# A change to a kernel

A Trainium2 kernel in raw Bass. Each change is traced through the code before it is run; then its result is given, and at the end why.

## The inputs

From the reference program:

~~~python
D_MODEL = 1024
BATCH = 1
SEQ = 1024
DEPTH = 1
CHUNK = 64
D_MIX = D_MODEL
D_A = D_MIX // 2
H_A = 4
C_A = D_A // H_A
MIX_BLOCK = 128
D_B = D_MIX - D_A
HEAD_DIM = 64
H_B = D_B // HEAD_DIM
KV_B = 2
GQA = H_B // KV_B
WINDOW = 128
WIN_CHUNKS = WINDOW // CHUNK
N_BUCKETS = 32
MAX_DISTANCE = 128
IN_WIDTH = 2 * D_A + D_B + 2 * KV_B * HEAD_DIM
D_FF = -(-8 * D_MODEL // (3 * 256)) * 256
EPS = 1e-6
NEG = -1e30
kernel_name = "hybrid_sgu_swa_sink_t5_trunk"
_drawn_inputs = setup_inputs
def setup_inputs(seed: int = 0) -> dict:
    key = jax.random.key(seed)
    ks = jax.random.split(key, 18)
    f32 = jnp.float32
    nrm = lambda k, shape, s: jax.random.normal(k, shape, f32) * s
    return {
        "x": nrm(ks[0], (BATCH, SEQ, D_MODEL), 1.0),
        "mix_norm_g": 1.0 + nrm(ks[1], (DEPTH, D_MODEL), 0.05),
        "w_in": nrm(ks[2], (DEPTH, D_MODEL, IN_WIDTH), D_MODEL ** -0.5),
        "sgu_ln_g": 1.0 + nrm(ks[3], (DEPTH, D_A), 0.05),
        "sgu_ln_b": nrm(ks[4], (DEPTH, D_A), 0.02),
        "sgu_w": nrm(ks[5], (DEPTH, H_A, MIX_BLOCK, MIX_BLOCK), MIX_BLOCK ** -0.5),
        "sgu_b": 1.0 + nrm(ks[6], (DEPTH, H_A, MIX_BLOCK), 0.1),
        "sinks": nrm(ks[7], (DEPTH, H_B), 0.5),
        "rel_bias": nrm(ks[8], (N_BUCKETS, H_B), 0.5),
        "group_norm_g": 1.0 + nrm(ks[9], (DEPTH, D_MIX), 0.05),
        "w_out": nrm(ks[10], (DEPTH, D_MIX, D_MODEL), D_MIX ** -0.5),
        "ffn_norm_g": 1.0 + nrm(ks[11], (DEPTH, D_MODEL), 0.05),
        "w_gate": nrm(ks[12], (DEPTH, D_MODEL, D_FF), D_MODEL ** -0.5),
        "w_up": nrm(ks[13], (DEPTH, D_MODEL, D_FF), D_MODEL ** -0.5),
        "w_down": nrm(ks[14], (DEPTH, D_FF, D_MODEL), D_FF ** -0.5),
        "final_norm_g": 1.0 + nrm(ks[15], (D_MODEL,), 0.05),
    }
def setup_inputs(seed=0):
    import zlib
    import numpy as np
    out = dict(_drawn_inputs(seed))
    spreads = {}
    factors = {'sgu_ln_g': 11.454, 'sgu_ln_b': 27.865, 'sinks': 46.696, 'sgu_b': 3.105}
    for name, (base, spread) in spreads.items():
        noise = np.random.default_rng([zlib.crc32(name.encode()), seed]).standard_normal(out[name].shape)
        drawn = base * np.exp(spread * noise) if base else spread * noise
        out[name] = __import__('jax').numpy.asarray(drawn.astype(out[name].dtype))
    for name, factor in factors.items():
        out[name] = (out[name] * factor).astype(out[name].dtype)
    return out
~~~

## The kernel

This version passes the check below. Parts that the changes do not touch are left out, as marked.

~~~python
import concourse.bass as bass
from concourse import mybir
from contextlib import ExitStack
def bucket_runs(chunk, window, n_buckets, max_distance):
    nb = n_buckets // 2
    exact = nb // 2
    assert max_distance == exact * 2 ** ((nb - exact) // 2)
    def bucket(rel):
        n = abs(rel)
        far = n if n < exact else min(exact + (n * n // (exact * exact)).bit_length() - 1, nb - 1)
        return (nb if rel > 0 else 0) + far
    runs = []
    for at, rel in enumerate(range(1 - window, chunk)):
# ... lines 14 to 18 left out
def hybrid_trunk_layer(nc, x, xT, mix_gT, w_in, sgu_ln_g, sgu_ln_b, sgu_w, sgu_b, sinks, rel_bias,
# ... lines 20 to 22 left out
    P = 128
    ROWS, D = x.shape
# ... lines 25 to 27 left out
    HA = sgu_w.shape[0]
# ... lines 29 to 41 left out
    C = 512
    HT = T // 2
    assert T == 8 and K == 8 and HA == 4 and G == 4 and D == 2 * C and DA == C
    BASE = -(-(nc.sbuf_usable_end - nc.sbuf_bytes_remaining) // 64) * 64
    def at(name, kb, shape, dtype=F32):
        n = 4
        for s in shape[1:]:
            n *= s
        offset = BASE + int(kb * 1024)
        assert offset + n <= nc.sbuf_usable_end, name
        return nc.alloc_sbuf_tensor_at(name, shape, dtype, offset=offset)
# ... lines 53 to 71 left out
    sgu_wT, Bc = at("sgu_wT", 202, [P, HA, P]), at("Bc", 204, [P, HA, P])
    NV = K + 2 * HA
    vecs, ones = at("vecs", 206, [NV, P]), at("ones", 206.5, [P, P])
    PR = ("P1", "P2", "P6", "P5", "P7", "P3", "P4")
    D_AT = {"D2": (64, 72, 176), "D1": (80, 88, 88), "D3": (0, 16, 16), "D4": (32, 48, 48)}
# ... lines 77 to 80 left out
    GP, U, V = at("GP", 168, [P, 4, C]), at("U", 40, [P, 4, C]), at("V", 56, [P, 4, C])
    W = [at("W0", 190, [P, C]), at("W1", 30, [P, C])]
    s1 = [at(f"s1_{i}", 112 + 2 * i, [P, 4, P]) for i in range(4)]
    s2 = [at(f"s2_{i}", 120 + 2 * i, [P, 4, P]) for i in range(4)]
    stg = [at(f"stg{i}", 160 + 2 * i, [P, 4, P]) for i in range(4)]
    stg_x = [at(f"stg_x{k}", 160 + 2 * k, [P, C]) for k in range(4)]
    wA_hi = [at(f"wA_hi{i}", 96 + 4 * i, [P, 4, P], F32R) for i in range(4)]
    wA_raw = [at(f"wA_raw{i}", 98 + 4 * i, [P, 4, P]) for i in range(4)]
    wA_lo = [at(f"wA_lo{i}", 98 + 4 * i, [P, 4, P], F32R) for i in range(4)]
# ... lines 90 to 97 stand in the diff
    S = at("S", 16, [P, KV, 2, 2, WIN])
    pT = at("pT", 8, [P, 2, C])
    yb = [at(f"yb{s}", a, [P, 2, G, P], F32R) for s, a in enumerate((12, 20))]
    yb_raw = at("yb_raw", 24, [P, G, P])
    yb_sq, yb_sum4 = at("yb_sq", 184, [P, G, P]), at("yb_sum4", 206, [P, P])
# ... lines 103 to 109 stand in the diff
    x2_sq_last = at("x2_sq_last", 16, [P, D])
    QT = HT
    B11 = at("B11", 128, [P, QT, 2, 4, P], F32R)
# ... lines 113 to 119 left out
    COMBO_HI.update(B11=B11[:, :, 0], B21=B21[:, :, 0])
    COMBO_LO.update(B11=B11[:, :, 1], B21=B21[:, :, 1])
# ... lines 122 to 133 left out
    WQ = C // 2
# ... lines 135 to 165 left out
    x2_dram = nc.dram_tensor("x2_rows", [T, P, D], F32, kind="Internal")
    a_dram = {n: nc.dram_tensor(f"act_{n}", [IT, P, C], F32, kind="Internal") for n in ("A11", "A12", "A22", "S1", "S2", "S3", "S4")}
    wT_dram = nc.dram_tensor("w_down_T", [IT, 4, P, C], F32, kind="Internal")
    xt = x.rearrange("(t p) d -> t p d", p=P)
    assert tuple(xT.shape) == (2, K, P, C) and tuple(mix_gT.shape) == (P, K)
# ... lines 171 to 177 left out
    ITEMS = ["k", "v"]
    UNITS = [(c, h) for c in ITEMS for h in range(2)]
    IN_A = {"P1": (0, 0), "P2": (0, 1), "P7": (1, 0), "P3": (0, 1), "P4": (1, 1)}
# ... lines 181 to 202 stand in the diff
        return 4 * ADDED.index(p) + i + 1
    def corner_at(p, i):
        return 4 + 4 * CORNERS.index(p) + CORNER_ORDER[p].index(i) + 1
# ... lines 206 to 209 left out
    IDX = {(p, m): 2 * n + m for n, p in enumerate(PR) for m in range(2)}
    NP = 2 * len(PR)
# ... lines 212 to 216 left out
    def out_at(r, n):
        return OUT.index((r, n)) + 1
    H2_BANK = {(r, kh): 7 for r in range(T) for kh in range(2)}
# ... lines 220 to 224 left out
    DOWN_BANK.update(P6=DOWN_BANK["P1"], P7=DOWN_BANK["P1"], P4=DOWN_BANK["P1"], P5=DOWN_BANK["P2"], P3=DOWN_BANK["P2"])
    DOWN_A = {"P1": "A11", "P2": "A12", "P3": "S4", "P4": "A22", "P5": "S1", "P6": "S2", "P7": "S3"}
    DOWN_T = {"P5": 1, "P6": 3, "P7": 0, "P4": 2}
# ... lines 228 to 238 left out
    def done_at(i, p, m):
        return IN_PRODUCTS + NP * i + IDX[p, m] + 1
    WARM = 15
    ROOT_BANK, MIX_BANK = (2, 7), (3, 4)
    STORES = [[slice(0, D)]] * (T - 1) + [[slice(0, C), slice(C, D)]]
    with ExitStack() as ctx:
        ps = ctx.enter_context(nc.psum_tensor("ps", [P, 8, C], F32))
        def sem(name):
            return ctx.enter_context(nc.semaphore(name))
        ident_set, ident_ready, consts_ready, zero_ready = (sem(n) for n in ("ident_set", "ident_ready", "consts_ready", "zero_ready"))
        wv0_in, rel_in, setup_in, ffng_in, fin_in = (
            sem(n) for n in ("wv0_in", "rel_in", "setup_in", "ffng_in", "fin_in"))
        bias_out, bias_in, rel_built = sem("bias_out"), sem("bias_in"), sem("rel_built")
        setup_T, gains_ready, wT_copied, wT_ready, rowsum_done, Bc_ready, sinks_ready = (
            sem(n) for n in ("setup_T", "gains_ready", "wT_copied", "wT_ready", "rowsum_done", "Bc_ready", "sinks_ready"))
        x_in = [sem(f"x_in{s}") for s in range(4)]
        x_sq, x_mse, x_rstd, rstd_T, roots_ready, hT_hi_ready, hT_ready = (
            sem(n) for n in ("x_sq", "x_mse", "x_rstd", "rstd_T", "roots_ready", "hT_hi_ready", "hT_ready"))
        block_in = [sem(f"block_in{k}") for k in range(K)]
        LOADED = [16 if k == 0 else 32 for k in range(K)]
        wv_hi_ready, wv_split = sem("wv_hi_ready"), sem("wv_split")
        va_done, v_ready, v_bn, v_stats, v_mse, v_rstd, vn_ready = (
            sem(n) for n in ("va_done", "v_ready", "v_bn", "v_stats", "v_mse", "v_rstd", "vn_ready"))
# ... lines 262 to 268 stand in the diff
        vwin_T, vwin_ready = sem("vwin_T"), sem("vwin_ready")
        logits_done, s_added, s_max, negm_ready, sinkd_ready, p_ready, sinke_ready, den_ready, rden_ready, pn_ready = (
            sem(n) for n in ("logits_done", "s_added", "s_max", "negm_ready", "sinkd_ready", "p_ready", "sinke_ready",
                             "den_ready", "rden_ready", "pn_ready"))
        p_T, pT_ready, pv_done, ybraw_ready, yb_hi_ready, yb_ready, yb_squared, yb_summed, yb_halved, yb_T, yb_totalled, msB_ready, rB_ready = (
            sem(n) for n in ("p_T", "pT_ready", "pv_done", "ybraw_ready", "yb_hi_ready", "yb_ready", "yb_squared", "yb_summed", "yb_halved", "yb_T", "yb_totalled",
                             "msB_ready", "rB_ready"))
        wo_hi_ready, wo_split = sem("wo_hi_ready"), sem("wo_split")
        x2_stored = [sem(f"x2_stored{s}") for s in range(3)]
        out_done, out_added, x2_sq, ms2_ready, rstd2_ready, x2n_ready, h2_T, h2_ready = (
            sem(n) for n in ("out_done", "out_added", "x2_sq", "ms2_ready", "rstd2_ready", "x2n_ready", "h2_T",
                             "h2_ready"))
        A11_in, A12_in, A2_in = ([sem(f"{n}_in{m}") for m in range(2)] for n in ("A11", "A12", "A2"))
        w_hi_ready, w_split, w_summed = sem("w_hi_ready"), sem("w_split"), sem("w_summed")
        T2_raw, T4_raw, combo_raw, combo_hi, combo_ready = (sem(n) for n in ("T2_raw", "T4_raw", "combo_raw", "combo_hi", "combo_ready"))
        prod_done, copied, c_summed, silu_done, a_ready, a_summed = (
            sem(n) for n in ("prod_done", "copied", "c_summed", "silu_done", "a_ready", "a_summed"))
        A11_out = [sem(f"A11_out{n}") for n in range(2)]
        A22_out, A12_S_out = sem("A22_out"), sem("A12_S_out")
        wd_in, wd_summed, wd_out = sem("wd_in"), sem("wd_summed"), sem("wd_out")
        y_in, step_hi, step_split, step_done, prod_out, y_added = (
            sem(n) for n in ("y_in", "step_hi", "step_split", "step_done", "prod_out", "y_added"))
        half_sq, half_mse = sem("half_sq"), sem("half_mse")
        x2n_half = sem("x2n_half")
# ... lines 293 to 295 left out
        def _(sp):
# ... lines 297 to 306 left out
            def in_block(dst, i, f, kh, done):
                c, ks = 2 * (i % 2) + f, slice(4 * kh, 4 * kh + 4)
                if i >= 2:
                    sp.dma_start(dst[:], w_in_k[:, ks, c * P:(c + 1) * P]).then_inc(done, 16)
                    return
                for g in range(KV):
                    col = 2 * DA + g * G * DH + c * DH
                    sp.dma_start(dst[:].rearrange("p k (g d) -> p k g d", g=KV)[:, :, g, :], w_in_k[:, ks, col:col + DH]).then_inc(done, 16)
            def woA_load(m):
                sp.dma_start(raw[m % 2][:], w_out[m * P:(m + 1) * P, :]).then_inc(raw_in[m % 2], 16)
# ... lines 317 to 356 left out
            sp.wait_ge(w_split, 2)
            for i in range(4):
                in_block(s1[i], i, 1, 0, slot_in[8 + i])
                in_block(stg[i], i, 1, 1, slot_in[8 + i])
            for i in range(4):
                sp.wait_ge(prod_done, 2 if i < 2 else 4)
                in_block(wB_raw[i], i, 0, 1, slot_in[4 + i])
            for k in range(4):
                sp.wait_ge(w_summed, k + 1)
                sp.dma_start(D_raw["D3"][:, k, :], xT[0, 4 + k]).then_inc(block_in[k], 16)
                sp.dma_start(stg_x[k][:], xT[0, k]).then_inc(block_in[k], 16)
# ... lines 368 to 405 stand in the diff
            def weights(i, block, m, extra=False):
                kh, f = {"A11": (0, 0), "A12": (1, 0), "A21": (0, 1), "A22": (1, 1)}[block]
                src = w_gu[m][:, 4 * kh:4 * kh + 4, (2 * i + f) * P:(2 * i + f + 1) * P]
                if extra:
                    sp.dma_start(A11x[m][:], src).then_inc(A12_in[m], 16)
                elif block == "A11":
                    if i:
                        sp.wait_ge(prod_done, done_at(i - 1, "P1", m))
                    sp.dma_start(w_r["P1", m][:], src).then_inc(A11_in[m], 16)
                elif block == "A12":
                    if i:
                        sp.wait_ge(prod_done, done_at(i - 1, "P2", m))
                    sp.dma_start(w_r["P2", m][:], src).then_inc(A12_in[m], 16)
                elif block == "A21":
                    if i:
                        sp.wait_ge(w_summed, summed_at(i - 1, "S3", m))
                    sp.dma_start(A21s[m][:], src).then_inc(A2_in[m], 16)
                else:
                    if i:
                        sp.wait_ge(w_split, split_at(i - 1, "P4", m))
                    sp.dma_start(A22s[m][:], src).then_inc(A2_in[m], 16)
# ... lines 427 to 471 left out
            def wd_load(n):
# ... lines 473 to 475 left out
                for f in range(2):
                    src = w_down_f[2 * i + f].rearrange("p (h n) -> p h n", h=2)[:, :, q * WQ:(q + 1) * WQ]
                    sp.dma_start(wd[:, 2 * f:2 * f + 2, :], src).then_inc(wd_in, 16)
            def wd_store(n):
                i, q = n // 2, n % 2
                sp.wait_ge(wd_summed, 4 * n + 4)
                dst = wT_dram.ap()[i].rearrange("t p n -> p t n")[:, :, q * WQ:(q + 1) * WQ]
                sp.dma_start(dst, wd[:]).then_inc(wd_out, 16)
            def step_load(s):
# ... lines 485 to 489 left out
                if p in DOWN_W:
                    f, h = DOWN_W[p]
                    src = w_down_f[2 * j + f][:, h * C:(h + 1) * C]
                else:
                    src = wT_dram.ap()[j, DOWN_T[p]]
# ... lines 495 to 564 left out
        def _(pool):
# ... lines 566 to 600 left out
            combine = nc.gpsimd.tensor_tensor
# ... lines 602 to 610 left out
            for i in range(4):
                pool.wait_ge(slot_in[i], 2 * BLOCK[i])
                pool.wait_ge(w_summed, i + 1)
                combine(s2[i][:], s1[i][:], s2[i][:], ALU.subtract).then_inc(w_summed, 1)
            for k in range(4):
                pool.wait_ge(d_scaled, D_SCALED["D3"] + 2 * k + 2)
                combine(D_raw["D3"][:, k], D_raw["D3"][:, k], stg_x[k][:], ALU.subtract).then_inc(d_summed, 1)
            for k in range(4):
                pool.wait_ge(d_scaled, D_SCALED["D4"] + k + 1)
                combine(D_raw["D4"][:, k], D_raw["D4"][:, k], D_raw["D2"][:, k], ALU.subtract).then_inc(d_summed, 1)
            def gate(g):
                h, half = GATES[g]
                if g == 0:
                    pool.wait_ge(ya_mixed, 2 * HA)
                pool.wait_ge(u_ready, g + 1)
                slot = vn[:, h, HT * half:HT * half + HT].rearrange("p t n -> p (t n)")
                combine(slot, slot, GATE_U[g], ALU.mult).then_inc(ya_gated, 1)
            def ya_sum(n):
                dst, src, squared = YA_SUMS[n]
                pool.wait_ge(ya_squared, squared)
                if n:
                    pool.wait_ge(ya_summed, n)
                combine(V[:, dst], V[:, dst], V[:, src], ALU.add).then_inc(ya_summed, 1)
            def rootA(half):
                cs = slice(HT * half, HT * half + HT)
                pool.wait_ge(ssqA_ready, half + 1)
                root(ssqA[:, cs], msA[:, cs], rA[:, cs], DA, msA_ready, rA_ready, half + 1)
# ... lines 638 to 650 stand in the diff
            ya_sum(1)
            gate(4)
            gate(5)
# ... lines 654 to 660 left out
            def w_sum(i, n, m):
                sub = nc.gpsimd.tensor_tensor
                if n == "S1":
# ... lines 664 to 666 left out
                    sub(w_r["P5", m][:], A21s[m][:], A22s[m][:], ALU.add).then_inc(w_summed, 1)
                elif n == "S2":
# ... lines 669 to 673 left out
                    pool.wait_ge(w_summed, summed_at(i, "S1", m))
# ... lines 675 to 760 left out
        def _(pe):
# ... lines 762 to 814 left out
            def unit(j):
                c, half = UNITS[j]
                pe.wait_ge(w_split, ITEMS.index(c) + 1)
                if j >= 2:
                    pe.wait_ge(c_out, j - 1)
# ... lines 820 to 824 left out
            IN_ROWS.update({p: (D_hi[n][:], D_lo[n][:]) for p, n in (("P6", "D2"), ("P5", "D1"), ("P7", "D3"), ("P4", "D4"))})
            def in_product(p, i):
                pe.wait_ge(w_split, in_split_at(p, i))
                if p == "P1":
                    if i < 2:
                        pe.wait_ge(c_out, 3 + i)
                    else:
                        pe.wait_ge(roots_ready, i - 1)
                elif p == "P2":
                    if i < 2:
                        pe.wait_ge(v_ready, T)
                    else:
                        pe.wait_ge(c_summed, added_at("P2", i - 2))
                elif p == "P6":
                    pe.wait_ge(combo_ready, 4)
                    pe.wait_ge(copied, copied_at("P1", i))
                elif p == "P5":
                    pe.wait_ge(combo_ready, 8)
                    if i < 2:
# ... lines 844 to 861 stand in the diff
                    last = split_mm(ps[:, in_bank(p, i), :], (hi[:, k], lo[:, k]), (rows[0][:, k], rows[1][:, k]), k == 0 and not onto, k == 3, onto)
                last.then_inc(prod_done, 1)
            def spatial(m):
                h, half = m // 2, m % 2
                pe.wait_ge(vn_ready, T)
                if m >= 2:
                    pe.wait_ge(ya_mixed, m - 1)
# ... lines 869 to 873 left out
            def ya_totals(half):
                slot, summed = YA_TOTAL_AT[half]
                pe.wait_ge(ya_summed, summed)
                if half == 0:
                    pe.wait_ge(c_out, corner_at("P4", 3))
                else:
                    pe.wait_ge(ssqA_ready, 1)
                for t in range(HT):
                    last = nc.tensor.transpose(ps[:, 7, t * P:(t + 1) * P], V[:, slot, t * P:(t + 1) * P], ident[:])
# ... lines 883 to 961 left out
            for i in IN_ORDER["P4"][:3]:
                in_product("P4", i)
            probs_T(0, 0)
            in_product("P4", IN_ORDER["P4"][3])
# ... lines 966 to 969 left out
            def out_unit(r, n):
# ... lines 971 to 974 left out
                else:
                    pe.wait_ge(c_out, corner_at("P4", u))
                if n < 2:
# ... lines 978 to 984 stand in the diff
                    pe.wait_ge(yb_ready, r + 1)
                    lhs = [yb[r % 2][:, hl] for hl in range(2)]
                    rhs = (woB_hi, woB_lo)
                cs = slice(h * C, (h + 1) * C)
                for k in range(4):
                    if n == 2 and r == 0:
                        pe.wait_ge(wo_split, HA + k + 1)
                    last = split_mm(ps[:, u % 3, :], (lhs[0][:, k, :], lhs[1][:, k, :]), (rhs[0][:, k, cs], rhs[1][:, k, cs]), k == 0, k == 3)
                last.then_inc(out_done, 1)
            def h2_transposed(r, kh):
                if r == T - 1 and kh == 0:
# ... lines 996 to 998 left out
                if r == T - 2 and kh:
                    pe.wait_ge(out_added, out_at(T - 2, 3))
                elif r == T - 1:
                    pe.wait_ge(out_added, out_at(T - 1, 2 + kh))
                elif r or kh:
                    pe.wait_ge(h2_ready, 2 * r + kh)
# ... lines 1005 to 1041 left out
            def product(i, p, m):
# ... lines 1043 to 1077 left out
                dst = ps[:, bank(i, p, m), :].rearrange("p (t n) -> p t n", n=P)
# ... lines 1079 to 1119 left out
        def _(act_e):
# ... lines 1121 to 1172 left out
            def in_weight_hi(p, i):
                if p == "P1":
                    act_e.wait_ge(slot_in[i], 2 * BLOCK[i])
                elif p == "P2":
                    act_e.wait_ge(slot_in[4 + i], BLOCK[i])
                    act_e.wait_ge(prod_done, 2 if i < 2 else 4)
                elif p == "P6":
                    act_e.wait_ge(w_summed, 4 + i + 1)
                    act_e.wait_ge(prod_done, in_at("P1", i))
# ... lines 1182 to 1197 stand in the diff
                    act_e.wait_ge(d_summed, k + 1)
                else:
                    act_e.wait_ge(block_in[k if n == "D3" else 4 + k], LOADED[k if n == "D3" else 4 + k] + {"D2": 32, "D3": 80, "D4": 48}[n])
# ... lines 1201 to 1204 left out
            def d_to_hi(n, k):
                if n == "D1":
                    act_e.wait_ge(d_scaled, D_SCALED["D1"] + k + 1)
                else:
                    act_e.wait_ge(d_summed, 4 + k + 1 if n == "D2" else 8 + k + 1 if n == "D3" else 12 + k + 1)
                actv(D_hi[n][:, k], D_raw[n][:, k], ACT.Copy).then_inc(combo_hi, 1)
            def product_copy(p, i):
                act_e.wait_ge(prod_done, in_at(p, i))
                if p == "P1":
                    act_e.wait_ge(d_summed, i + 1)
                dst = {"P1": GP, "P6": U, "P5": V}[p]
                actv(dst[:, i], ps[:, in_bank(p, i), :], ACT.Copy).then_inc(copied, 1)
            def u_gelu(g):
                act_e.wait_ge(c_out, corner_at(CORNERS[g // 2], 2 + g % 2))
                actv(GATE_U[g], GATE_U[g], ACT.Gelu_apprx_tanh).then_inc(u_ready, 1)
            def ya_slot(g):
                h, half = GATES[g]
                return vn[:, h, HT * half:HT * half + HT]
# ... lines 1223 to 1233 stand in the diff
                if g == 0:
                    act_e.wait_ge(c_out, corner_at("P7", 1))
                elif g >= 4:
                    act_e.wait_ge(ya_summed, g - 3)
                actv(V[:, SQUARE_TO[g]], ya_slot(g).rearrange("p t n -> p (t n)"), ACT.Square).then_inc(ya_squared, 1)
# ... lines 1239 to 1241 left out
            def woA_piece(m):
                act_e.wait_ge(raw_in[m % 2], 32 + 16 * (m // 2))
                if m == 0:
                    act_e.wait_ge(gains_ready, 1)
                    act_e.wait_ge(prod_done, in_at("P6", 3))
                    act_e.wait_ge(d_summed, 16)
                actv(woA_hi[:, m, :], raw[m % 2][:], ACT.Copy, scale=grp_g[:, m:m + 1]).then_inc(wo_hi_ready, 1)
            for i in range(4):
                in_weight_hi("P1", i)
# ... lines 1251 to 1262 left out
            in_weight_hi("P6", 0)
            d_scale("D3", 0)
            product_copy("P1", 2)
            in_weight_hi("P6", 1)
            d_scale("D3", 1)
            d_scale("D3", 2)
            in_weight_hi("P6", 2)
            product_copy("P1", 3)
            d_scale("D3", 3)
            in_weight_hi("P6", 3)
            in_weight_hi("P5", 0)
            d_scale("D4", 0)
            d_scale("D4", 1)
            d_to_hi("D3", 0)
            in_weight_hi("P5", 1)
            d_scale("D4", 2)
            d_scale("D4", 3)
            d_to_hi("D3", 1)
            in_weight_hi("P5", 2)
            d_to_hi("D3", 2)
            d_to_hi("D3", 3)
# ... lines 1284 to 1330 stand in the diff
            def probabilities(r):
                act_e.wait_ge(negm_ready, r + 1)
                for g in range(KV):
# ... lines 1334 to 1358 left out
            def yb_square(r):
# ... lines 1360 to 1362 left out
                else:
                    act_e.wait_ge(c_out, corner_at("P3", 3))
# ... lines 1365 to 1369 left out
            def woB_piece(t):
                act_e.wait_ge(block_in[t], LOADED[t] + 80 + 32)
                if t == 0:
                    act_e.wait_ge(prod_done, in_at("P4", 1))
                elif t == 2:
                    act_e.wait_ge(ya_gated, 6)
                actv(woB_hi[:, t, :], woB_raw[t][:], ACT.Copy, scale=grp_g[:, HA + t:HA + t + 1]).then_inc(wo_hi_ready, 1)
# ... lines 1377 to 1379 left out
                    act_e.wait_ge(h2_T, 2 * r)
                actv((x2n if r < T - 1 else x2_sq_last)[:], xr[r % 3][:], ACT.Square, accum_out=ssq2[:, r:r + 1]).then_inc(x2_sq, 1)
            def h2_split(r, kh):
# ... lines 1383 to 1388 stand in the diff
                else:
                    dst = B22_raw[:, r - HT] if kh else T23_raw[:, r - HT, 1]
                    actv(dst.rearrange(flat), src, ACT.Copy).then_inc(combo_raw, 1)
# ... lines 1392 to 1401 left out
            def weight_hi(i, p, m):
# ... lines 1403 to 1412 left out
                else:
                    act_e.wait_ge(w_summed, summed_at(i, {"P5": "S1", "P6": "S2", "P7": "S3", "P3": "S4"}[p], m))
                    if i == 0 and p == "P3":
                        act_e.wait_ge(x2n_ready, T)
                src = A22s[m] if p == "P4" else w_r[p, m]
# ... lines 1418 to 1438 stand in the diff
            woB_piece(2)
            for r in range(T):
                if r + 1 < T:
# ... lines 1442 to 1447 stand in the diff
                    probs_to_sbuf(r + 1, 1)
                    if r:
                        h2_split(r - 1, 0)
# ... lines 1451 to 1474 left out
            def copy_product(i, n):
# ... lines 1476 to 1479 left out
                if n == 0:
                    dst = G1
                    if i:
                        act_e.wait_ge(a_ready, 4 * i - 3)
                elif n == 1:
                    dst = U1[i % 2]
# ... lines 1486 to 1491 left out
                elif n == 2:
                    dst = G2
                    if i:
                        act_e.wait_ge(a_ready, 4 * i - 1)
                elif n == 3:
                    dst = U2
                    if i:
                        act_e.wait_ge(A12_S_out, 80 * i)
                elif n == 4:
                    dst = G5
                    if i:
                        act_e.wait_ge(a_ready, 4 * i)
                else:
                    dst = U5
# ... lines 1506 to 1607 left out
        def _(dve):
# ... lines 1609 to 1630 left out
            def woA_piece(m):
                dve.wait_ge(wo_hi_ready, m + 1)
                if m == 0:
                    dve.wait_ge(prod_done, in_at("P5", 3))
                stt(woA_lo[:, m, :], raw[m % 2][:], grp_g[:, m:m + 1], woA_hi[:, m, :].bitcast(F32), ALU.mult, ALU.subtract).then_inc(wo_split, 1)
# ... lines 1636 to 1674 left out
            def evict(j):
# ... lines 1676 to 1678 left out
                rows = slice(CH + half * C, CH + (half + 1) * C)
                if j == 0:
                    dve.wait_ge(zero_ready, 3)
# ... lines 1682 to 1689 stand in the diff
                if n == "D1":
                    dve.wait_ge(d_summed, 4 + k + 1)
                tt(D_lo[n][:, k], D_raw[n][:, k], D_hi[n][:, k].bitcast(F32), ALU.subtract).then_inc(combo_ready, 1)
            def ya_mix(m):
                h, half = m // 2, m % 2
                dve.wait_ge(mix_done, m + 1)
                if m == 0:
                    dve.wait_ge(Bc_ready, 1)
                stt(vn[:, h, HT * half:HT * half + HT], ps[:, MIX_BANK[m % 2], :].rearrange("p (t n) -> p t n", n=P), ln_g[:, h:h + 1],
# ... lines 1699 to 1709 stand in the diff
                if p == "P4":
                    dve.wait_ge(prod_done, in_at(p, i))
                    src = ps[:, in_bank(p, i), :]
                else:
                    dve.wait_ge(c_summed, added_at(p, i))
                    src = {"P2": GP, "P7": V, "P3": U}[p][:, i]
                if i < 2:
                    if p == "P2" and i == 0:
                        dve.wait_ge(prod_done, in_at("P6", 3))
                    if p == "P7" and i == 0:
                        dve.wait_ge(ya_gated, 2)
                    chunks = "p (c q) -> p c q"
                    stt(qT[half][:, :, 2 * i + f, :], src.rearrange(chunks, q=CH), SCALE, roots[half][:].rearrange(chunks, q=CH), ALU.mult, ALU.mult).then_inc(c_out, 1)
                else:
                    tt(GATE_U[2 * CORNERS.index(p) + i - 2], src, roots[half][:], ALU.mult).then_inc(c_out, 1)
# ... lines 1725 to 1731 stand in the diff
                nc.vector.tensor_reduce(ssqA[:, HT * half:HT * half + HT], ps[:, 7, :].rearrange("p (t n) -> p t n", n=P), AX.X, ALU.add).then_inc(ssqA_ready, 1)
            evict(0)
            for i in range(4):
                in_weight_lo("P1", i)
# ... lines 1736 to 1740 left out
            in_weight_lo("P2", 0)
            in_weight_lo("P2", 1)
# ... lines 1743 to 1745 left out
            in_weight_lo("P2", 2)
            in_weight_lo("P2", 3)
# ... lines 1748 to 1750 left out
            in_weight_lo("P6", 0)
            in_weight_lo("P6", 1)
            product_add("P2", 0)
            d_to_lo("D1", 2)
            d_to_lo("D1", 3)
            product_add("P2", 1)
            ya_mix(4)
            ya_mix(5)
            in_weight_lo("P6", 2)
            product_add("P2", 2)
            corner("P2", 2)
            in_weight_lo("P6", 3)
            in_weight_lo("P5", 0)
            product_add("P2", 3)
            corner("P2", 3)
            ya_mix(6)
            ya_mix(7)
            for i in range(1, 4):
                in_weight_lo("P5", i)
            for k in range(4):
# ... lines 1771 to 1804 stand in the diff
            in_weight_lo("P4", 2)
            def add_bias(r):
                if r == 0:
# ... lines 1808 to 1812 left out
                for g in range(KV):
                    last = tt(S[:, g].rearrange("p c a j -> p c (a j)"), ps[:, 3 + g, :].rearrange("p (c n) -> p c n", c=2),
                              bias[:, g].rearrange("p a j -> p (a j)").unsqueeze(1).to_broadcast([P, 2, 2 * WIN]), ALU.add)
# ... lines 1816 to 1822 left out
            def maxima(r):
# ... lines 1824 to 1827 left out
                tt(sink_d, neg_m, neg_sink, ALU.subtract).then_inc(sinkd_ready, 1)
# ... lines 1829 to 1870 left out
            def h2_lo(r, kh):
                flat = "p k n -> p (k n)"
                if r < HT:
                    dve.wait_ge(combo_raw, 2 * r + kh + 1)
                    hi, lo = ((B11, B21)[kh][:, r, hl].rearrange(flat) for hl in range(2))
# ... lines 1876 to 1889 left out
            def h2_T3(r):
                T3 = T23_raw[:, r - HT, 1].rearrange("p k n -> p (k n)")
                dve.wait_ge(combo_raw, 2 * r + 2)
                tt(T3, ps[:, H2_BANK[r, 1], :], T3, ALU.subtract).then_inc(h2_ready, 1)
            def T2_to_lo(t):
                flat = "p k n -> p (k n)"
                dve.wait_ge(combo_hi, D_SPLIT + t + 1)
                dve.wait_ge(T4_raw, t + 1)
                tt(T23_lo[:, t, 0].rearrange(flat), T23_raw[:, t, 0].rearrange(flat), COMBO_HI["T2"][:, t].rearrange(flat).bitcast(F32),
                   ALU.subtract).then_inc(combo_ready, 1)
            def combo_to_lo(n):
                c = "p t k n -> p t (k n)"
                dve.wait_ge(combo_hi, D_SPLIT + HT + COMBOS.index(n) + 1)
                tt(COMBO_LO[n].rearrange(c), COMBO_RAW[n].rearrange(c), COMBO_HI[n].rearrange(c).bitcast(F32), ALU.subtract).then_inc(combo_ready, 1)
            def weight_lo(i, p, m):
                dve.wait_ge(w_hi_ready, split_at(i, p, m))
                if p == "P1" and i:
                    dve.wait_ge(w_summed, summed_at(i, "S3", m))
                elif p == "P2":
                    dve.wait_ge(w_summed, summed_at(i, "S4", m))
                elif p == "P5":
                    dve.wait_ge(w_summed, summed_at(i, "S2", m))
                elif p == "P6":
                    dve.wait_ge(w_summed, summed_at(i, "S4", m))
# ... lines 1914 to 1938 stand in the diff
            normal_probs(1)
            add_out(0, 1)
            add_out(1, 0)
            woB_piece(1)
            for r in range(T):
# ... lines 1944 to 1949 left out
                if r == 0:
                    ya_total_sums(1)
# ... lines 1952 to 1963 left out
                if r + 2 < T:
                    normal_probs(r + 2)
# ... lines 1966 to 1971 stand in the diff
                if r == T - 3:
                    weight_lo(0, "P1", 0)
# ... lines 1974 to 1980 left out
            def sum_product(i, n):
                g, m = n // 2, n % 2
                dst = ((G1, U1[i % 2]), (G5, U5), (G2, U2))[g][m]
                p = ("P2", "P7", "P3")[g]
                dve.wait_ge(prod_done, done_at(i, p, m))
                dve.wait_ge(copied, IN_COPIES + 6 * i + (1, 5, 3)[g] + m)
                tt(dst[:], ps[:, bank(i, p, m), :], dst[:], ALU.add).then_inc(c_summed, 1)
            def gate(i, n):
                dve.wait_ge(silu_done, 4 * i + n + 1)
                if n < 3:
                    u = (U1[i % 2], U5, U2)[n]
                    dve.wait_ge(c_summed, IN_ADDS + 6 * i + 2 * n + 2)
# ... lines 1993 to 2124 left out
~~~

## The check

Each version is built for the chip and then run in the instruction-level simulator with its race detector on. The run must end, and the outputs must be finite and agree with the reference within bounds. A version can fail by a data race, a semaphore race, a deadlock, NaN or inf, wrong values, a read of memory that it has not written, or a refusal by the build. The simulator fills memory that was never written with NaN and refuses most reads of bytes that still belong to an earlier tile.

## Change 1, to the kernel above

~~~diff
--- before.py
+++ after.py
@@ -90,8 +90,7 @@
     wB_hi = [at(f"wB_hi{i}", 128 + 4 * i, [P, 4, P], F32R) for i in range(4)]
     wB_raw = [at(f"wB_raw{i}", 130 + 4 * i, [P, 4, P]) for i in range(4)]
     wB_lo = [at(f"wB_lo{i}", 130 + 4 * i, [P, 4, P], F32R) for i in range(4)]
-    w4_raw = [at(f"w4_raw{i}", 20 + 2 * i, [P, 4, P]) for i in range(2)]
-    w4_lo = [at(f"w4_lo{i}", 20 + 2 * i, [P, 4, P], F32R) for i in range(2)]
+    s2_lo = [at(f"s2_lo{i}", 120 + 2 * i, [P, 4, P], F32R) for i in range(4)]
     qT = [at("qT0", 168, [P, NCH // 2, G, CH]), at("qT1", 176, [P, NCH // 2, G, CH])]
     V2 = at("V2", 0, [P, NCH, KV, DH])
     bias = at("bias", 188, [P, KV, 2, WIN])
@@ -103,7 +102,7 @@
     ya = at("ya", 96, [P, T, 2, HA, P], F32R)
     woA_hi, woA_lo = at("woA_hi", 64, [P, HA, D], F32R), at("woA_lo", 80, [P, HA, D], F32R)
     woB_hi, woB_lo = at("woB_hi", 32, [P, G, D], F32R), at("woB_lo", 48, [P, G, D], F32R)
-    woB_raw = [at(f"woB_raw{j}", 144 + 4 * j, [P, D]) for j in range(4)]
+    woB_raw = [at(f"woB_raw{j}", 128 + 4 * j, [P, D]) for j in range(4)]
     xr = [at(f"xr{s}", a, [P, D]) for s, a in enumerate((160, 164, 26))]
     x2n = at("x2n", 196.25, [P, D])
     ffn_gB = at("ffn_gB", 202, [P, D])
@@ -181,22 +180,22 @@
     IN_BANK_A, IN_BANK_B = (0, 1, 2, 7), (5, 6)
     IN_ORDER = {p: (2, 3, 0, 1) if p == "P4" else (0, 1, 2, 3) for p in PR}
     CORNER_ORDER = {p: (2, 3, 0, 1) if p in ("P2", "P4") else (0, 1, 2, 3) for p in PR}
-    IN_SPLITS = {p: (0, 2, 1, 3) if p == "P4" else (0, 1, 2, 3) for p in PR}
     BLOCK = (32, 32, 16, 16)
-    IN_SLOT = tuple(4 * b for b in BLOCK) + tuple((3 if i < 2 else 2) * b for i, b in enumerate(BLOCK)) + tuple((2 if i < 2 else 3) * b for i, b in enumerate(BLOCK))
+    IN_SLOT = tuple(n * b for n in (4, 2, 3) for b in BLOCK)
     D_SCALED, D_SPLITS = {"D2": 0, "D1": 4, "D3": 8, "D4": 16}, ("D2", "D1", "D3", "D4")
-    COPIED, ADDED, CORNERS = ("P1", "P6", "P5"), ("P2", "P7", "P3"), ("P2", "P7", "P3", "P4")
+    COPIED, ADDED, CORNERS = ("P1", "P6", "P5"), ("P2", "P5", "P7", "P3"), ("P2", "P7", "P3", "P4")
     CORNER = {"P2": (0, 1), "P7": (1, 0), "P3": (0, 0), "P4": (1, 1)}
     GATES = ((0, 1), (2, 1), (1, 0), (3, 0), (0, 0), (2, 0), (1, 1), (3, 1))
     GATE_U = (GP[:, 2], GP[:, 3], V[:, 2], V[:, 3], U[:, 2], U[:, 3], W[0][:], W[1][:])
     SQUARE_TO = (1, 0, 2, 3, 0, 3, 0, 3)
     YA_SUMS = ((1, 0, 2), (2, 3, 4), (2, 0, 5), (2, 3, 6), (1, 0, 7), (1, 3, 8))
+    YA_ROWS = (2, 3, 4, 5, 0, 1, 6, 7)
     YA_TOTAL_AT = ((2, 4), (1, 6))
-    IN_PRODUCTS, W_SPLITS, W_SUMS, D_SPLIT, IN_COPIES, IN_ADDS = 32, 30, 16, 16, 12, 12
+    IN_PRODUCTS, W_SPLITS, W_SUMS, D_SPLIT, IN_COPIES, IN_ADDS = 32, 30, 16, 16, 12, 16
     def in_at(p, i):
         return 4 + 4 * PR.index(p) + IN_ORDER[p].index(i) + 1
     def in_split_at(p, i):
-        return 2 + 4 * PR.index(p) + IN_SPLITS[p].index(i) + 1
+        return 2 + 4 * PR.index(p) + i + 1
     def copied_at(p, i):
         return 4 * COPIED.index(p) + i + 1
     def added_at(p, i):
@@ -262,7 +261,7 @@
         raw_in = [sem(f"raw_in{s}") for s in range(2)]
         slot_in = [sem(f"slot_in{n}") for n in range(NSLOT)]
         d_scaled, d_summed = sem("d_scaled"), sem("d_summed")
-        uv_added, c_out = sem("uv_added"), sem("c_out")
+        c_out = sem("c_out")
         mix_done, ya_mixed, u_ready, ya_gated, ya_hi_ready, ya_ready, ya_total, ya_squared, ya_summed, ssqA_ready, msA_ready, rA_ready = (
             sem(n) for n in ("mix_done", "ya_mixed", "u_ready", "ya_gated", "ya_hi_ready", "ya_ready", "ya_total", "ya_squared", "ya_summed",
                              "ssqA_ready", "msA_ready", "rA_ready"))
@@ -368,38 +367,31 @@
             sp.wait_ge(prod_done, in_at("P1", 3))
             for k in range(4):
                 sp.dma_start(D_raw["D4"][:, k, :], xT[1, 4 + k]).then_inc(block_in[4 + k], 16)
-            sp.wait_ge(ya_mixed, 2 * HA)
-            sp.dma_start(ffn_gB[:], ffn_norm_g.partition_broadcast(P)).then_inc(ffng_in, 16)
             for i in range(4):
+                sp.wait_ge(w_split, in_split_at("P5", i))
+                in_block(s1[i], i, 0, 1, slot_in[8 + i])
                 sp.wait_ge(prod_done, in_at("P6", i))
                 in_block(wA_raw[i], i, 1, 0, slot_in[i])
                 sp.wait_ge(d_summed, 8 + i + 1)
                 in_block(stg[i], i, 0, 0, slot_in[i])
             for i in range(4):
-                sp.wait_ge(prod_done, in_at("P5", i))
-                in_block(wB_raw[i], i, 0, 1, slot_in[4 + i])
-                if i == 1:
-                    sp.wait_ge(w_summed, 10)
-                    woA_load(0)
-            sp.wait_ge(w_summed, 12)
-            woA_load(1)
+                sp.wait_ge(w_summed, 8 + i + 1)
+                in_block(s2[i], i, 1, 1, slot_in[4 + i])
+            for m in range(2):
+                sp.wait_ge(w_summed, 12 + 2 * m + 2)
+                woA_load(m)
+            sp.wait_ge(ya_mixed, 2 * HA)
+            sp.dma_start(ffn_gB[:], ffn_norm_g.partition_broadcast(P)).then_inc(ffng_in, 16)
             for m in range(2, 4):
                 sp.wait_ge(wo_split, m - 1)
                 woA_load(m)
-            sp.wait_ge(prod_done, in_at("P7", 3))
-            for i in range(2, 4):
-                in_block(w4_raw[i - 2], i, 1, 1, slot_in[8 + i])
-            for i in range(2):
-                sp.wait_ge(prod_done, in_at("P3", i))
-                in_block(wB_raw[i], i, 1, 1, slot_in[4 + i])
             for i in range(2):
                 sp.wait_ge(wo_split, 3 + i)
                 sp.dma_start(xr[i][:], xt[i]).then_inc(x_in[i], 16)
             sp.wait_ge(prod_done, in_at("P3", 3))
             sp.dma_start(xr[2][:], xt[2]).then_inc(x_in[2], 16)
-            for n, t in enumerate((0, 2, 1, 3)):
-                sp.wait_ge(ya_ready, 5 + n)
-                sp.wait_ge(ya_squared, 5 + n)
+            for t in IN_ORDER["P4"]:
+                sp.wait_ge(prod_done, in_at("P4", t))
                 for g in range(KV):
                     row = DA + (g * G + t) * DH
                     sp.dma_start(woB_raw[t][g * DH:(g + 1) * DH, :], w_out[row:row + DH, :]).then_inc(block_in[t], 16)
@@ -638,13 +630,11 @@
             gate(0)
             gate(1)
             for i in range(4):
+                pool.wait_ge(slot_in[8 + i], 3 * BLOCK[i])
+                combine(s1[i][:], s1[i][:], s2[i][:], ALU.subtract).then_inc(w_summed, 1)
+            for i in range(4):
                 pool.wait_ge(slot_in[i], 4 * BLOCK[i])
                 combine(wA_raw[i][:], stg[i][:], wA_raw[i][:], ALU.subtract).then_inc(w_summed, 1)
-            for i in range(4):
-                pool.wait_ge(copied, copied_at("P5", i))
-                combine(U[:, i], U[:, i], V[:, i], ALU.add).then_inc(uv_added, 1)
-                pool.wait_ge(slot_in[4 + i], 2 * BLOCK[i])
-                combine(wB_raw[i][:], wB_raw[i][:], s2[i][:], ALU.subtract).then_inc(w_summed, 1)
             ya_sum(0)
             gate(2)
             gate(3)
@@ -844,18 +834,20 @@
                         pe.wait_ge(c_summed, added_at("P2", i + 2))
                     else:
                         pe.wait_ge(copied, copied_at("P5", i - 2))
+                        pe.wait_ge(c_summed, added_at("P5", i - 2))
                 elif p == "P7":
                     pe.wait_ge(combo_ready, 12)
                     pe.wait_ge(copied, copied_at("P6", i))
                 elif p == "P3":
                     if i < 2:
                         pe.wait_ge(copied, copied_at("P5", i + 2))
+                        pe.wait_ge(c_summed, added_at("P5", i + 2))
                     else:
                         pe.wait_ge(c_summed, added_at("P3", i - 2))
                 else:
                     pe.wait_ge(combo_ready, 16)
                     pe.wait_ge(c_summed, added_at("P7", i))
-                hi, lo = (wA_hi[i], wA_lo[i]) if p in ("P1", "P6", "P7") else (wB_hi[i], w4_lo[i - 2] if p == "P4" and i >= 2 else wB_lo[i])
+                hi, lo = (wA_hi[i], wA_lo[i]) if p in ("P1", "P6", "P7") else (wB_hi[i], (s2_lo if p == "P4" else wB_lo)[i])
                 onto = p in ("P6", "P7", "P4")
                 rows = IN_ROWS[p]
                 for k in range(4):
@@ -978,7 +970,7 @@
                     if u == 0:
                         pe.wait_ge(wo_split, HA)
                     if r % HT == 0:
-                        pe.wait_ge(ya_ready, 8 if r else 6)
+                        pe.wait_ge(ya_ready, 8 if r else 4)
                     lhs = [ya[:, r, hl] for hl in range(2)]
                     rhs = (woA_hi, woA_lo)
                 else:
@@ -1182,16 +1174,15 @@
                 elif p == "P5":
                     act_e.wait_ge(prod_done, in_at("P2", i))
                 elif p == "P7":
+                    act_e.wait_ge(w_summed, 12 + i + 1)
+                elif p == "P3":
                     act_e.wait_ge(w_summed, 8 + i + 1)
-                elif p == "P3":
-                    act_e.wait_ge(w_summed, 12 + i + 1)
-                elif i < 2:
-                    act_e.wait_ge(slot_in[4 + i], 3 * BLOCK[i])
-                else:
-                    act_e.wait_ge(slot_in[8 + i], 3 * BLOCK[i])
+                    act_e.wait_ge(prod_done, in_at("P5", i))
+                else:
+                    act_e.wait_ge(slot_in[4 + i], 2 * BLOCK[i])
                     act_e.wait_ge(prod_done, in_at("P3", i))
                 hi = (wA_hi if p in ("P1", "P6", "P7") else wB_hi)[i]
-                src = s2[i] if p == "P6" else s1[i] if p == "P5" else w4_raw[i - 2] if p == "P4" and i >= 2 else (wA_raw if p in ("P1", "P7") else wB_raw)[i]
+                src = {"P1": wA_raw, "P2": wB_raw, "P6": s2, "P5": s1, "P7": wA_raw, "P3": s1, "P4": s2}[p][i]
                 actv(hi[:], src[:], ACT.Copy).then_inc(w_hi_ready, 1)
             def d_scale(n, k):
                 if n == "D1":
@@ -1223,11 +1214,10 @@
             def ya_hi_rows(g):
                 h, half = GATES[g]
                 act_e.wait_ge(ya_gated, g + 1)
-                if g == 0:
-                    act_e.wait_ge(w_summed, 16)
-                    act_e.wait_ge(w_split, in_split_at("P5", 3))
                 if g == 2:
                     act_e.wait_ge(prod_done, in_at("P7", 3))
+                if g == 0:
+                    act_e.wait_ge(prod_done, in_at("P4", 1))
                 actv(ya[:, HT * half:HT * half + HT, 0, h, :], ya_slot(g), ACT.Copy).then_inc(ya_hi_ready, 1)
             def ya_square(g):
                 act_e.wait_ge(ya_gated, g + 1)
@@ -1284,47 +1274,33 @@
             u_gelu(0)
             in_weight_hi("P5", 3)
             u_gelu(1)
-            product_copy("P6", 0)
-            d_to_hi("D4", 0)
-            product_copy("P6", 1)
-            d_to_hi("D4", 1)
-            product_copy("P6", 2)
-            d_to_hi("D4", 2)
-            in_weight_hi("P7", 0)
-            product_copy("P6", 3)
-            d_to_hi("D4", 3)
-            in_weight_hi("P7", 1)
-            product_copy("P5", 0)
-            in_weight_hi("P7", 2)
-            product_copy("P5", 1)
-            in_weight_hi("P7", 3)
-            product_copy("P5", 2)
-            in_weight_hi("P3", 0)
-            product_copy("P5", 3)
-            in_weight_hi("P3", 1)
+            for i in range(4):
+                product_copy("P6", i)
+                d_to_hi("D4", i)
+            for i in range(4):
+                product_copy("P5", i)
+                in_weight_hi("P7", i)
+            for i in range(4):
+                in_weight_hi("P3", i)
             woA_piece(0)
-            in_weight_hi("P3", 2)
             woA_piece(1)
-            in_weight_hi("P3", 3)
-            ya_hi_rows(0)
-            ya_hi_rows(1)
             ya_square(0)
             ya_square(1)
             u_gelu(2)
             u_gelu(3)
+            woA_piece(2)
             value_copy(0)
             value_copy(1)
-            woA_piece(2)
             in_weight_hi("P4", 0)
-            woA_piece(3)
             value_copy(2)
             value_copy(3)
+            in_weight_hi("P4", 1)
+            woA_piece(3)
+            ya_square(2)
             ya_hi_rows(2)
-            ya_square(2)
+            ya_square(3)
+            ya_hi_rows(3)
             in_weight_hi("P4", 2)
-            ya_hi_rows(3)
-            ya_square(3)
-            in_weight_hi("P4", 1)
             u_gelu(4)
             in_weight_hi("P4", 3)
             u_gelu(5)
@@ -1383,6 +1359,8 @@
                 flat = "p k n -> p (k n)"
                 act_e.wait_ge(h2_T, 2 * r + kh + 1)
                 src = ps[:, H2_BANK[r, kh], :]
+                if r == 0:
+                    act_e.wait_ge(*((ya_ready, 2 * HA) if kh else (wo_split, 2 * HA)))
                 if r < HT:
                     actv((B11, B21)[kh][:, r, 0].rearrange(flat), src, ACT.Copy)
                     actv(T14_raw[:, r, kh].rearrange(flat), src, ACT.Copy).then_inc(combo_raw, 1)
@@ -1418,21 +1396,19 @@
                 actv(w_h[p, m][:], src[:], ACT.Copy).then_inc(w_hi_ready, 1)
             for _half in probabilities(0):
                 pass
+            ya_square(4)
             ya_hi_rows(4)
-            ya_square(4)
+            ya_square(5)
             ya_hi_rows(5)
-            ya_square(5)
             u_gelu(6)
             u_gelu(7)
             probs_to_sbuf(0, 0)
-            ya_hi_rows(6)
-            ya_square(6)
             probs_to_sbuf(0, 1)
-            ya_hi_rows(7)
-            ya_square(7)
             woB_piece(0)
             yb_to_sbuf(0)
             yb_square(0)
+            ya_square(6)
+            ya_square(7)
             for _half in probabilities(1):
                 pass
             woB_piece(1)
@@ -1442,6 +1418,8 @@
                     probs_to_sbuf(r + 1, 0)
                 if r == 0:
                     woB_piece(3)
+                    for g in YA_ROWS[HT:]:
+                        ya_hi_rows(g)
                 if r:
                     x2_square(r - 1)
                 if r + 1 < T:
@@ -1682,8 +1660,8 @@
                 tt((kT if c == "k" else vT)[:, rows], ps[:, j % 2, :], roots[half][:], ALU.mult).then_inc(c_out, 1)
             def in_weight_lo(p, i):
                 dve.wait_ge(w_hi_ready, in_split_at(p, i))
-                hi, lo = (wA_hi[i], wA_lo[i]) if p in ("P1", "P6", "P7") else (wB_hi[i], w4_lo[i - 2] if p == "P4" and i >= 2 else wB_lo[i])
-                src = s2[i] if p == "P6" else s1[i] if p == "P5" else w4_raw[i - 2] if p == "P4" and i >= 2 else (wA_raw if p in ("P1", "P7") else wB_raw)[i]
+                hi, lo = (wA_hi[i], wA_lo[i]) if p in ("P1", "P6", "P7") else (wB_hi[i], (s2_lo if p == "P4" else wB_lo)[i])
+                src = {"P1": wA_raw, "P2": wB_raw, "P6": s2, "P5": s1, "P7": wA_raw, "P3": s1, "P4": s2}[p][i]
                 tt(lo[:], src[:], hi[:].bitcast(F32), ALU.subtract).then_inc(w_split, 1)
             def d_to_lo(n, k):
                 dve.wait_ge(combo_hi, 4 * D_SPLITS.index(n) + k + 1)
@@ -1699,11 +1677,10 @@
                     Bc[:, h, :].unsqueeze(1).to_broadcast([P, HT, P]), ALU.mult, ALU.add).then_inc(ya_mixed, 1)
             def product_add(p, i):
                 dve.wait_ge(prod_done, in_at(p, i))
-                if p == "P2":
-                    dve.wait_ge(copied, copied_at("P1", i))
-                else:
-                    dve.wait_ge(uv_added, i + 1)
-                dst = {"P2": GP, "P7": V, "P3": U}[p]
+                dve.wait_ge(copied, copied_at({"P2": "P1", "P5": "P6", "P7": "P5", "P3": "P6"}[p], i))
+                if p == "P3":
+                    dve.wait_ge(c_summed, added_at("P5", i))
+                dst = {"P2": GP, "P5": U, "P7": V, "P3": U}[p]
                 tt(dst[:, i], ps[:, in_bank(p, i), :], dst[:, i], ALU.add).then_inc(c_summed, 1)
             def corner(p, i):
                 f, half = CORNER[p]
@@ -1725,7 +1702,7 @@
             def ya_lo_rows(g):
                 h, half = GATES[g]
                 rows = slice(HT * half, HT * half + HT)
-                dve.wait_ge(ya_hi_ready, g + 1)
+                dve.wait_ge(ya_hi_ready, YA_ROWS.index(g) + 1)
                 tt(ya[:, rows, 1, h, :], vn[:, h, rows], ya[:, rows, 0, h, :].bitcast(F32), ALU.subtract).then_inc(ya_ready, 1)
             def ya_total_sums(half):
                 dve.wait_ge(ya_total, half + 1)
@@ -1771,34 +1748,38 @@
                 d_to_lo("D3", k)
             for k in range(3):
                 d_to_lo("D4", k)
-            in_weight_lo("P7", 0)
             corner("P2", 0)
             corner("P2", 1)
+            product_add("P5", 0)
             d_to_lo("D4", 3)
-            for i in range(1, 4):
-                in_weight_lo("P7", i)
+            in_weight_lo("P7", 0)
+            product_add("P5", 1)
+            in_weight_lo("P7", 1)
+            product_add("P5", 2)
+            in_weight_lo("P7", 2)
+            product_add("P5", 3)
+            in_weight_lo("P7", 3)
             in_weight_lo("P3", 0)
             in_weight_lo("P3", 1)
             product_add("P7", 0)
             corner("P7", 0)
             in_weight_lo("P3", 2)
-            woA_piece(0)
+            in_weight_lo("P3", 3)
             product_add("P7", 1)
             corner("P7", 1)
-            in_weight_lo("P3", 3)
+            woA_piece(0)
             product_add("P7", 2)
             corner("P7", 2)
-            ya_lo_rows(0)
             woA_piece(1)
             product_add("P7", 3)
             corner("P7", 3)
-            ya_lo_rows(1)
+            woA_piece(2)
             product_add("P3", 0)
             corner("P3", 0)
-            woA_piece(2)
+            in_weight_lo("P4", 0)
             product_add("P3", 1)
             corner("P3", 1)
-            in_weight_lo("P4", 0)
+            in_weight_lo("P4", 1)
             woA_piece(3)
             product_add("P3", 2)
             corner("P3", 2)
@@ -1914,25 +1895,22 @@
                 src = A22s[m] if p == "P4" else w_r[p, m]
                 tt(w_l[p, m][:], src[:], w_h[p, m][:].bitcast(F32), ALU.subtract).then_inc(w_split, 1)
             add_bias(0)
-            in_weight_lo("P4", 1)
             product_add("P3", 3)
+            corner("P3", 3)
             in_weight_lo("P4", 3)
-            corner("P3", 3)
             maxima(0)
             ya_lo_rows(2)
             corner("P4", 2)
-            ya_lo_rows(3)
             corner("P4", 3)
             normal_probs(0)
+            ya_lo_rows(3)
+            corner("P4", 0)
             ya_lo_rows(4)
-            corner("P4", 0)
             ya_lo_rows(5)
             corner("P4", 1)
-            ya_lo_rows(6)
-            ya_total_sums(0)
             add_bias(1)
             maxima(1)
-            ya_lo_rows(7)
+            ya_total_sums(0)
             yb_lo(0)
             add_out(0, 0)
             woB_piece(0)
@@ -1966,6 +1944,9 @@
                 if r and r + 1 < T:
                     h2_lo(r - 1, 1)
                 add_out(r, 3)
+                if r == 0:
+                    for g in YA_ROWS[HT:]:
+                        ya_lo_rows(g)
                 if r == T - 2:
                     T2_to_lo(0)
                     T2_to_lo(1)
~~~

### Trace

1. The diff, in order:
- Tiles: `w4_raw`/`w4_lo` (20 KB) go, `s2_lo[i]` aliases `s2[i]` (120+2i), `woB_raw[j]` moves from 144+4j to 128+4j.
- Tables: `IN_SPLITS` goes, `IN_SLOT` is recounted, `ADDED` gains P5, `YA_ROWS` is new, `IN_ADDS` is 16; `uv_added` goes.
- SP: `s1[i]` takes block (0,1), `s2[i]` takes (1,1); the first two `woA` loads and the `woB` loads get new waits, and the `ffn_gB` load moves behind those two `woA` loads.
- Pool: P3 sums go to `s1` (first), P7 sums second; the U+V add goes.
- PE: extra `c_summed` waits for P5/P3; P4 lo is `s2_lo`; `ya_ready` 4.
- ACT: new weight sources and waits, new order, late `ya_hi_rows`, waits at `h2_split(0, ·)`.
- DVE: `product_add("P5", i)` is new; order changes; ya rows 4-7 go late.

2. Slot counts. `slot_in[8+i]` has loads s1, stg, s1, so `3 * BLOCK[i]` is 96 for i=0 and 48 for i=3. `slot_in[4+i]` has `wB_raw` then `s2`: 64 and 32, as P4 waits. `slot_in[i]` keeps 4. The new tuple gives exactly (4, 2, 3). The counts close.

3. Is `s1` overwritten too soon? The load follows `sp.wait_ge(w_split, in_split_at("P5", i))` = 15+i. That value needs all P6 splits, and P6's hi waits `w_summed` 4+i+1, so Pool's S2 sums (reading s1) are done too. P5's lo follows its hi, so both readers have finished. Pool then forms `s1 - s2` with s2 still S2, since the (1,1) load waits `w_summed` 8+i+1. The f/kh arguments (0,1) and (1,1) are those of the removed loads. Closed.

4. Sum numbering. Pool now makes s1 sums 9..12 and wA sums 13..16. P3 waits 8+i+1, P7 waits 12+i+1, `woA_load(m)` waits 14 and 16, when stg 0-1 and stg 2-3 are consumed. They agree.

5. Weight tiles. P3 hi writes `wB_hi[i]` after P5 product i. P4 hi waits `in_at("P3", i)`; P4 lo lands on `s2_lo[i]`, whose raw bytes arrived through `slot_in[4+i]`. PE reads `s2_lo` only for P4, after `w_split`. Hi and lo both run 0,1,2,3 for P4, so `2 + 4*6 + i + 1` counts correctly; PE's first, i=2, waits 29, when blocks 0..2 are split. Closed.

6. ya rows. `ya` is 32 KB at 96: rows 0-3 at 96..112 (wA), rows 4-7 at 112..128 (s1, s2). Half-0 gates are 2,3,4,5, the first four in `YA_ROWS`, and `ya_hi_rows` issues 2,3,4,5, then 0,1,6,7. PE's wait of 4 at r=0 covers rows 0-3; 8 at r=4 covers the rest. `ya_hi_rows(0)` waits P4 product 1, last in order 2,3,0,1, so s2_lo is no longer read. Closed.

7. `woB_raw[t]` now lies on `wB_hi[t]`/`wB_lo[t]`; the load waits `in_at("P4", t)`, the last reader. Its next owner is B11, 128..144, written by `h2_split(0, 0)`, which now waits `wo_split` 8, so both ACT and DVE readers are finished. The kh=1 write waits `ya_ready` 8, so the vn reads of the late rows are done by then; the B21 address is left out.

8. Added numbering. DVE issues P2 0..3, P5 0..3, P7, P3, matching `ADDED`. For P5 i=2, PE waits `copied_at("P5", 0)` and `added_at("P5", 0)` = 5, so both readers of bank 5 or 6 finish before the rewrite. P3 i=0 waits for P5 i=2 likewise. Write-after-read closes.

9. Do the two readers of the P5 bank have an order between them? The new DVE line is `tt(dst[:, i], ps[:, in_bank(p, i), :], dst[:, i], ALU.add)`, behind `prod_done >= in_at("P5", i)` and `copied >= copied_at("P6", i)`. ACT keeps `product_copy("P5", i)`, behind `prod_done >= in_at("P5", i)` alone, and it reads `ps[:, in_bank("P5", i), :]` into V. For i=0: `prod_done` reaches 17 and both are released. DVE's wait is for P6's copy 0 (`copied` 5), not for P5's (`copied` 9); ACT waits for no `c_summed`. ACT issues P6 copies 0..3 with D4 between, then P5 copy 0. DVE issues D4 lo 0..2, two corners, then the add. No edge joins the pair. For i=1..3 the interleaving with `in_weight_hi("P7", ·)` gives no edge from copy i to add i either: P7 lo i-1 depends on hi i-1, which precedes copy i.

10. Does read against read matter? The Trainium skill's PSUM page says two different engines on one bank and quadrant at once raise `PSUM_COLLISION`, ScalarE read with VectorE read included, and readers mostly get wrong data. Both accesses cover all 128 partitions of one bank. The removed code read that bank once: ACT copied it to V and Pool added V to U. So the change creates an unordered pair in one bank. Whether the race detector reports two reads is not settled by the printed lines.

11. U itself: ACT writes `U[:, i]` for P6, then `copied_at("P6", i)` gates the DVE add; P3's add waits `c_summed` for P5. V: P7's add waits `copied_at("P5", i)`. Closed.

12. Cycles. PE P5 i=3 needs `copied_at("P5", 1)`, behind ACT's P7 hi 0, which needs `w_summed` 13. That needs SP's loop through P5 splits, P6 products and D3 sums, none needing P5 products; gates 0-1 need `u_gelu(0)`, `u_gelu(1)`, issued before. No cycle. DVE's `in_weight_lo("P4", 0)` now precedes `product_add("P3", 1)`, which PE's P3 i=3 awaits; it needs `value_copy(0)` and `value_copy(1)`. The PE position of those transposes is left out, so this stays open without a finding.

13. `ya_square(6)`/`(7)` follow `yb_square(0)`; ya_sum(4) and (5) follow them, and DVE's `ya_total_sums(1)` stands in the r=0 trip. PE's place for `ya_totals(1)` is left out.

14. Weighing: buffers, counts and sums close. The only printed fault is the unordered ACT and DVE reads of banks 5 and 6 for P5, both released by the same `prod_done` value. The forecast is a PSUM bank conflict, held with moderate confidence because both accesses are reads; a pass is the main alternative, and the order in step 12 is a smaller deadlock risk.

Verdict before the run: it fails with a data race (chance of passing: 46 in 100).

### Result

The version failed with a data race.

~~~text
PsumBankConflict: PSUM bank conflict (core 0): DVE READ(ps) and the earlier Activation READ(ps) both use PSUM bank 5, partitions 0-31, and nothing orders them: the earlier instruction is Activation instruction #109 and engine DVE is only synchronized with Activation instructions through #106.
Prior Instruction I-7217 : ACT Activation wait:S[prod_done]>=17 out=[dt.float32@V_105_set:[[2048, 128], [1, 512]]] in=[dt.float32@ps_set+2560:[[4096, 128], [1, 512]], 0, 1, 0] func=ActivationFunctionType.Copy  update:S[copied]++1
Current Instruction I-8785 : DVE TensorTensor wait:S[copied]>=5 out=[dt.float32@U_104_set:[[2048, 128], [1, 512]]] in=[dt.float32@ps_set+2560:[[4096, 128], [1, 512]], dt.float32@U_104_set:[[2048, 128], [1, 512]]] op=AluOpType.add  update:S[c_summed]++1
~~~

## Trying a fix

Step 9 already found this. The earlier instruction is `product_copy("P5", 0)`, released by `prod_done` 17; the DVE add waits only `copied` 5, so it reads bank 5 unordered. Its wait must name P5's own copy, `copied` 9+i, which includes P6's.

~~~diff
--- before.py
+++ after.py
@@ -1678,5 +1678,5 @@
             def product_add(p, i):
                 dve.wait_ge(prod_done, in_at(p, i))
-                dve.wait_ge(copied, copied_at({"P2": "P1", "P5": "P6", "P7": "P5", "P3": "P6"}[p], i))
+                dve.wait_ge(copied, copied_at({"P2": "P1", "P5": "P5", "P7": "P5", "P3": "P6"}[p], i))
                 if p == "P3":
                     dve.wait_ge(c_summed, added_at("P5", i))
~~~

ACT's four P6 copies precede its P5 copies, so `copied` 9+i orders both the bank read and `U[:, i]`. P5 copy i needs P7 hi 0 to i-1, whose Pool sums await no P5 add, and P5 product i awaits only add i-2, so no cycle shows. No count changes. The remaining risks are a left-out PE order around `value_copy` and `ya_totals`, or a later conflict that this one hid; a pass is more likely. Chance of passing: 77 in 100.

The patched version passed the check.

The run confirms that the added wait cures the fault in the simulator (not run on a chip); it tested no chip timing. The bank needs the two reads ordered, in either direction, and the wait gives one such order; it gives up overlapping the two reads. "waits only `copied` 5" is false: the add also waits `prod_done` 17. "awaits only add i-2" is false: P5 products 2 and 3 also wait `w_split`, `combo_ready` and `copied`. In the printed code P5 is the only product that two engines read from PSUM, so no other add needs this change.

## Why change 1 failed

The Trainium skill's PSUM page gives the rule: two engines on one bank and quadrant must be ordered, reads against reads included. Before the change only ACT read P5's products from PSUM; Pool added V to U in SBUF. With the repair, PE's two `copied` waits on P5 become redundant, since `c_summed` implies the copy. On a chip, overlapping reads risk `PSUM_COLLISION` (status 1004) and wrong data. This kernel on a chip: not run.

The trace in hindsight. Step 9 decided it and holds: it found the two reads and no edge from copy to add. It extends the gap to i=1 to 3, while the message stops at the first. Step 10 left open whether the detector reports two reads; the message settles that it does. Steps 8 and 14 name banks 5 and 6, the pair in `IN_BANK_B`, with `in_bank` left out; the message confirms bank 5. Step 12's deadlock doubt and step 13's placement doubt rested on left-out PE lines; the patched version keeps those orders and ran to the end, so neither stops the simulator.

To carry over. When an addition moves from SBUF copies to a direct PSUM read on another engine, check that it is ordered, in either direction, with the existing reader of that same bank's product: two reads by ScalarE and VectorE on one bank and quadrant already collide when they overlap.
